# A change to a kernel

A Trainium2 kernel in Tile. Each change is traced through the code before it is run; then its result is given, and at the end why.

## The inputs

From the reference program:

~~~python
D_MODEL = 1024
BATCH = 1
SEQ = 256
DEPTH = 2
N_MIXERS = 2
N_SSM_LAYERS = (DEPTH + 1) // 2
N_ATTN_LAYERS = DEPTH // 2
SSM_WIDTH = D_MODEL
SSM_GROUP = 16
SSM_GROUPS = SSM_WIDTH // SSM_GROUP
SSM_STATE = 64
DT_MIN = 1e-3
DT_MAX = 1e-1
HEAD_DIM = 128
N_HEADS = D_MODEL // HEAD_DIM
ATTN_WIDTH = N_HEADS * HEAD_DIM
ROT_DIM = HEAD_DIM // 4
ROPE_THETA = 500000.0
MOBA_BLOCK = 256
MOBA_TOPK = 3
Q_CHUNK = 128
NORM_EPS = 1e-6
CHUNK = 64
SUB_CHUNK = 16
POOL_WIDTH = 512
POOL_GROUPS = 4
POOL_WINDOWS = (2, 4, 8, 16)
POOL_GROUP_DIM = POOL_WIDTH // POOL_GROUPS
HGRN_HEADS = 4
HGRN_EXPAND = 128
HGRN_HEAD_DIM = 128
HGRN_FORGET = HGRN_HEADS * HGRN_EXPAND
HGRN_INPUT = HGRN_HEADS * HGRN_HEAD_DIM
N_BRANCHES = 2
D_IN = POOL_WIDTH + 2 * HGRN_FORGET + 2 * HGRN_INPUT + N_BRANCHES * D_MODEL
D_FF = 2816
EPS = 1e-6
_drawn_inputs = setup_inputs
def setup_inputs(seed=0):
    out = dict(first_inputs(seed))
    for name, value in second_inputs(seed + 1).items():
        if name != "x":
            out[name + "_2"] = value
    return out
def setup_inputs(seed=0):
    import zlib
    import numpy as np
    out = dict(_drawn_inputs(seed))
    spreads = {}
    factors = {'norm_g': 5.89,
     'ssm_a_re': 8.0,
     'ssm_b_re': 3.524,
     'ssm_b_im': 3.595,
     'ssm_c_re': 3.57,
     'ssm_c_im': 3.528,
     'ssm_b_glu': 8.0,
     'attn_q_gain': 8.0,
     'attn_k_gain': 8.0,
     'lb_logits_2': 183.042,
     'hgrn_norm_2': 192.795,
     'ffn1_norm_2': 8.0,
     'ffn1_w_gate_2': 3.776,
     'ffn1_w_up_2': 3.54,
     'ffn1_w_down_2': 3.532,
     'mix_norm_2': 32.544,
     'pool_scale_2': 64.0,
     'ffn2_norm_2': 8.0,
     'ffn2_w_gate_2': 3.787,
     'ffn2_w_up_2': 3.546,
     'ffn2_w_down_2': 3.543}
    for name, (base, spread) in spreads.items():
        noise = np.random.default_rng([zlib.crc32(name.encode()), seed]).standard_normal(out[name].shape)
        drawn = base * np.exp(spread * noise) if base else spread * noise
        out[name] = __import__('jax').numpy.asarray(drawn.astype(out[name].dtype))
    for name, factor in factors.items():
        out[name] = (out[name] * factor).astype(out[name].dtype)
    return out
~~~

## The kernel

This version passes the check below. Parts that the changes do not touch are left out, as marked.

~~~python
# ... lines 1 to 4 stand in the diff
from concourse import mybir
F32 = mybir.dt.float32
F32R = mybir.dt.float32r
I32 = mybir.dt.int32
U8 = mybir.dt.uint8
AF = mybir.ActivationFunctionType
ALU = mybir.AluOpType
AX = mybir.AxisListType
PSUM = bass.MemoryType.PSUM
P = 128
T = 256
D = 1024
KC = D // P
EPS = 1e-6
NEG = -3.0e38
LARGE = -1.0e30
TAIL = 2
class Core:
    def __init__(self, tc, ctx):
        self.tc = tc
        self.nc = tc.nc
        self.const = ctx.enter_context(tc.tile_pool(name="const", bufs=1))
        self.wp = ctx.enter_context(tc.tile_pool(name="wp", bufs=4))
        self.ap = ctx.enter_context(tc.tile_pool(name="ap", bufs=1))
        self.ps = ctx.enter_context(tc.tile_pool(name="ps", bufs=4, space=PSUM))
        self.n = 0
# ... lines 31 to 36 stand in the diff
        return self.ap.tile(shape, dtype, tag="e", name=self.name(name), bufs=8)
    def f(self, shape, name, dtype=F32):
        return self.ap.tile(shape, dtype, tag="f", name=self.name(name), bufs=5)
    def big(self, shape, name, dtype=F32):
        return self.ap.tile(shape, dtype, tag="big", name=self.name(name), bufs=1)
    def s(self, shape, name, bufs=4):
        return self.ap.tile(shape, F32, tag="s", name=self.name(name), bufs=8)
    def psum(self, tag, shape, name):
        return self.ps.tile(shape, F32, tag=tag, name=self.name(name), bufs=4)
    def raw(self, src, kc, cols):
        raw = self.wp.tile([P, kc, cols], F32, tag="raw", name=self.name("raw"), bufs=3)
        self.nc.sync.dma_start(raw, src.rearrange("(c p) n -> p c n", p=P))
        return raw
    def slab(self, src, kc, cols):
        nc = self.nc
        raw = self.raw(src, kc, cols)
        hi = self.wp.tile([P, kc, cols], F32R, tag="whi", name=self.name("whi"))
        lo = self.wp.tile([P, kc, cols], F32R, tag="wlo", name=self.name("wlo"))
        nc.scalar.copy(hi, raw)
        nc.vector.tensor_tensor(lo, raw, hi.bitcast(F32), op=ALU.subtract)
# ... lines 57 to 63 left out
    def gemm(self, w, x, kc, col=0):
        acc = self.psum("ps", [P, 2, T], "g")
        for m in range(2):
            c0 = col + m * P
# ... lines 68 to 71 left out
    def gemm_tok(self, w, x, kc):
        acc = self.psum("ps", [P, 2, 256], "gt")
# ... lines 74 to 83 left out
        nc.scalar.activation(hi, x, AF.Copy, scale=g)
# ... lines 85 to 90 left out
        for _ in range(3):
# ... lines 92 to 95 left out
    def col_stats(self, sq, blocks, n):
        nc = self.nc
        st = self.psum("acc", [P, blocks, 2], "st")
# ... lines 99 to 103 left out
    def rows(self, col, blocks):
        ps = self.psum("acc", [P, blocks * P], "row")
        for b in range(blocks):
            self.nc.tensor.matmul(ps[:, b * P:(b + 1) * P], col[:, b:b + 1].broadcast_to([P, P]), self.ident,
                                  start=True, stop=True)
        return ps
    def squares(self, h):
        nc = self.nc
        a = self.f([P, 2, T], "sqa")
        nc.scalar.square(a, h[:, 0:2])
        for k in range(2, KC, 2):
            b = self.f([P, 2, T], "sqb")
            nc.scalar.square(b, h[:, k:k + 2])
            nc.vector.tensor_add(a, a, b)
        nc.vector.tensor_add(a[:, 0], a[:, 0], a[:, 1])
        return a[:, 0]
    def rstd(self, sq, half=False):
        col = self.col_stats(sq, 2, D)
        ps = self.rows(col, 2)
        r = self.ap.tile([P, T], F32, tag="rstd", name=self.name("rstd"), bufs=2)
        self.nc.vector.tensor_copy(r, ps)
        if half:
            r2 = self.ap.tile([P, T], F32, tag="rstd", name=self.name("rstd2"), bufs=2)
            self.nc.scalar.mul(r2, ps, 0.5)
            return col, r, r2
        return col, r
# ... lines 130 to 137 left out
def ffn(K, h, g, w_gate, w_up, w_down):
    nc = K.nc
    NP = w_gate.shape[1] // 256
    xg = K.normed(h, g)
    sq = K.squares(h)
    acc = [K.psum("acc", [P, 2, T], "acc") for _ in range(3)]
    hid = []
    R = None
    def down(j, mp, w, first, last):
        for m in range(2):
            for k in range(2):
                c0 = (2 * mp + m) * P
                K.mm3(acc[mp][:, m], [a[:, k, c0:c0 + P] for a in w], [hid[j][:, i, k] for i in range(2)],
                      first and m == 0 and k == 0, last and m == 1 and k == 1)
    for j in range(NP):
        wg = K.slab(w_gate[:, j * 256:(j + 1) * 256], KC, 256)
        pg = K.gemm(wg, xg, KC)
        if R is None:
            _, R, R05 = K.rstd(sq, True)
            acc.append(K.psum("acc", [P, 2, T], "acc"))
        wu = K.slab(w_up[:, j * 256:(j + 1) * 256], KC, 256)
        pu = K.gemm(wu, xg, KC)
        t = K.f([P, 2, T], "ft")
        nc.vector.tensor_tensor(t, pg, bc2(R), op=ALU.mult)
        nc.scalar.activation(t, t, AF.Silu)
# ... lines 163 to 165 left out
        hid.append(hh)
        if 1 <= j <= NP - TAIL:
            w = K.slab(w_down[(j - 1) * 256:j * 256, :], 2, D)
            for mp in range(4):
                down(j - 1, mp, w, j == 1, False)
    w = [K.slab(w_down[j * 256:(j + 1) * 256, :], 2, D) for j in range(NP - TAIL, NP)]
    for mp in range(4):
        for i, j in enumerate(range(NP - TAIL, NP)):
            down(j, mp, w[i], False, j == NP - 1)
        t = K.f([P, 2, T], "ft")
        nc.vector.tensor_tensor(t, acc[mp], bc2(R05), op=ALU.mult)
        nc.vector.tensor_add(h[:, 2 * mp:2 * mp + 2], h[:, 2 * mp:2 * mp + 2], t)
G = 64
NS = 64
CH = 16
# ... lines 181 to 421 stand in the diff
            for i in range(2):
# ... lines 423 to 459 stand in the diff
            for q in range(4):
                dst, src = y[32 * q:32 * q + 32, 2 * b:2 * b + 2, t], yy[32 * t:32 * t + 32, :, q]
                if t == q:
                    nc.scalar.copy(dst, src)
                elif (t + q) % 2:
# ... lines 465 to 478 stand in the diff
        acc = K.gemm(w, (yhi, ylo), KC)
        t = K.f([P, 2, T], "gl")
        for m in range(2):
            nc.scalar.activation(t[:, m], acc[:, m], AF.Sigmoid, bias=b_glu[:, 2 * s + m:2 * s + m + 1])
        ms = slice(2 * s, 2 * s + 2)
        V.tensor_tensor(t, t, yf[:, ms], op=ALU.mult)
        V.tensor_tensor(t, t, zf[:, ms], op=ALU.mult)
        K.split(ohi[:, ms], olo[:, ms], t)
    for s in range(4):
        w = K.slab(w_out[:, s * 256:(s + 1) * 256], KC, 256)
        acc = K.gemm(w, (ohi, olo), KC)
        for m in range(2):
            hv = h[:, 2 * s + m].rearrange("p (j t) -> p j t", t=L)
            V.tensor_tensor(hv, acc[:, m].rearrange("p (t j) -> p j t", t=L), hv, op=ALU.add)
H = 8
RH = 16
def rope_tables(K, cos_sin, gain, name):
    V = K.nc.vector
    gb = K.s([P, 2, RH], "gb")
    K.nc.gpsimd.dma_start(gb, gain[0:2 * RH].rearrange("(o a c) -> o a c", o=1, a=2).broadcast_to([P, 2, RH]))
    col = K.c([P, 1], name + "c")
    K.nc.gpsimd.dma_start(col, gain.rearrange("(p o) -> p o", o=1))
    V.memset(col[0:2 * RH], 1.0)
    tab = K.c([P, 2, 2, 2, RH], name + "t")
    for cs in range(2):
        for half in range(2):
            V.tensor_tensor(tab[:, cs, half], cos_sin[:, cs], gb[:, half][:, None, :].broadcast_to([P, 2, RH]), op=ALU.mult)
    return tab, col
def attention(K, h, g, w_in, q_rope, k_rope, w_out):
    nc = K.nc
    V = nc.vector
    xg = K.normed(h, g)
    sq = K.squares(h)
    qk = K.big([P, 2, 2, D], "qk")
# ... lines 513 to 515 left out
    v = K.e([P, 2, D], "v")
    z = K.e([P, H, T], "z")
    R = None
    for which, (dst, (tab, gcol)) in enumerate(((qT, q_rope), (kT, k_rope))):
        ss = K.s([P, 2, H], "ss")
        for s in range(4):
            w = K.slab(w_in[:, which * D + s * 256:which * D + (s + 1) * 256], KC, 256)
            acc = K.gemm_tok(w, xg, KC)
            if R is None:
                col, R = K.rstd(sq)
# ... lines 526 to 531 left out
        ms = K.s([P, 2 * H], "ms")
        V.tensor_scalar(ms, ss.rearrange("p t h -> p (t h)"), 1.0 / P, EPS, op0=ALU.mult, op1=ALU.add)
        rs = K.rsqrt(ms, 2 * H)
        x = qk[:, which]
        for tt in range(2):
# ... lines 537 to 543 left out
        V.tensor_tensor(m[0], x1, tb(0, 0), op=ALU.mult)
        V.tensor_tensor(m[1], x2, tb(1, 1), op=ALU.mult)
        V.tensor_tensor(m[2], x2, tb(0, 1), op=ALU.mult)
        V.tensor_tensor(m[3], x1, tb(1, 0), op=ALU.mult)
        V.tensor_tensor(x1, m[0], m[1], op=ALU.subtract)
        V.tensor_tensor(x2, m[2], m[3], op=ALU.add)
        for hh in range(0, H, 2):
            tp = K.psum("acc", [P, 2, 2, P], "tp")
# ... lines 552 to 557 left out
        acc = K.gemm_tok(w, xg, KC)
        for tt in range(2):
            nc.scalar.activation(v[:, tt, s * 256:(s + 1) * 256], acc[:, tt], AF.Copy, scale=col[:, tt:tt + 1])
    scale = float(P) ** -0.5
    pts = []
    for hd in range(H):
# ... lines 564 to 567 left out
        V.tensor_tensor(p, sp, causal, op=ALU.add)
# ... lines 569 to 578 left out
        tp = K.psum("acc", [P, 3 * P], "ptp")
        for i in range(3):
            nc.tensor.transpose(tp[:, i * P:(i + 1) * P], p[:, i * P:(i + 1) * P], K.ident)
        pt = K.f([P, 3 * P], "pt")
# ... lines 583 to 590 left out
    for s in range(4):
        w = K.slab(w_in[:, 3 * D + s * 256:3 * D + (s + 1) * 256], KC, 256)
        acc = K.gemm(w, xg, KC)
        zz = z[:, 2 * s:2 * s + 2]
        V.tensor_tensor(zz, acc, bc2(R), op=ALU.mult)
# ... lines 596 to 603 left out
        acc = K.gemm(w, (ohi, olo), KC)
# ... lines 605 to 608 left out
PAD = 16
def lower_bounds(K, logits):
    nc = K.nc
    V = nc.vector
# ... lines 613 to 628 left out
    V.tensor_scalar(omb, omb, 0.0, None, op0=ALU.max)
# ... lines 630 to 633 left out
        V.tensor_scalar(z, x, 0.0, LARGE, op0=ALU.is_le, op1=ALU.mult)
        V.tensor_add(out[:, i], t, z)
    return [None, out]
def hgrn_pair(K, hp, q, k, b, v, at):
    nc = K.nc
    V = nc.vector
# ... lines 640 to 642 left out
    def diag(pt, masks, lhs=None):
        ps = K.psum("acc", [P, 2, 2, P], "lv")
# ... lines 645 to 655 left out
    for n, s in enumerate((1, 2, 4, 8, 16, 32)):
        E = K.f([P, 2 * T], "E")
# ... lines 658 to 681 left out
    ps = diag(E, None)
    for i in range(2):
        nc.scalar.copy(atd[i][0:64, :, 64:P], ps[0:64, i, :, 64:P])
    ps = K.psum("acc", [P, 2, P], "cr")
# ... lines 686 to 694 left out
def hybrid(K, h, g, w_in, pool_w, pool_scale, lb, hgrn_norm, w_pool, w_hgrn, w_out):
    nc = K.nc
    V = nc.vector
    xg = K.normed(h, g)
    sq = K.squares(h)
# ... lines 700 to 711 left out
    pw = K.f([P, 4, P], "pw")
    nc.gpsimd.dma_start(pw, pool_w.rearrange("g c d -> c g d"))
    R = None
    def proj(col):
        return K.gemm(K.slab(w_in[:, col:col + 256], KC, 256), xg, KC)
    for s in range(2):
        acc = proj(512 + 256 * s)
        if R is None:
            col, R = K.rstd(sq)
        qs = q[:, 2 * s:2 * s + 2]
        V.tensor_tensor(qs, acc, bc2(R), op=ALU.mult)
        nc.scalar.activation(qs, qs, AF.Silu)
    for s in range(2):
        acc = proj(1024 + 256 * s)
        sl = slice(2 * s, 2 * s + 2)
        z, l1 = K.f([P, 2, T], "fz"), K.f([P, 2, T], "l1")
        V.tensor_tensor(z, acc, bc2(R), op=ALU.mult)
        nc.scalar.activation(l1, z, AF.Abs)
        nc.scalar.activation(l1, l1, AF.Exp, scale=-1.0)
# ... lines 731 to 750 left out
        acc = K.gemm_tok(K.slab(w_in[:, 1536 + 256 * s:1792 + 256 * s], KC, 256), xg, KC)
        for tt in range(2):
# ... lines 753 to 755 left out
    for hp in range(2):
        o = hgrn_pair(K, hp, q, k, b, v, at)
        s2 = K.f([P, 2, T], "osq")
# ... lines 759 to 762 left out
        rs = K.col_stats(s2.rearrange("p i t -> p (i t)"), 4, P)
        rp = K.rows(rs, 4)
# ... lines 765 to 769 left out
        acc = proj(256 * s)
        V.tensor_tensor(u[:, 2 * s:2 * s + 2, PAD:], acc, bc2(R), op=ALU.mult)
    for s in range(2):
        acc = proj(2048 + 256 * s)
        V.tensor_tensor(og[:, 2 * s:2 * s + 2], acc, bc2(R), op=ALU.mult)
    gt = K.big([P, 2, KC, T], "gt")
    for s in range(8):
        acc = proj(2560 + 256 * s)
        V.tensor_tensor(gt[:, s // 4, 2 * (s % 4):2 * (s % 4) + 2], acc, bc2(R), op=ALU.mult)
    nc.scalar.activation(og, og, AF.Silu)
    for hp in range(2):
        sl = slice(2 * hp, 2 * hp + 2)
# ... lines 782 to 786 left out
    for i, w in enumerate(WINDOWS):
        nxt = K.e([P, 4, PAD + T], "ws")
        sh = w // 2
        n = PAD - w + 1
        V.tensor_add(nxt[:, i:, w - 1:], prev[:, i:, w - 1:], prev[:, i:, w - 1 - sh:PAD + T - sh])
        V.scalar_tensor_tensor(dd[:, i], nxt[:, i, PAD:], 1.0 / w, u[:, i, PAD:], op0=ALU.mult, op1=ALU.subtract)
        t = K.s([P, PAD], "pe")
        V.tensor_tensor(t, nxt[:, i, PAD:2 * PAD], K.inv[:, i], op=ALU.mult)
        V.tensor_tensor(dd[:, i, 0:PAD], t, u[:, i, PAD:2 * PAD], op=ALU.subtract)
        prev = nxt
    for i in range(0, 4, 2):
        pp = K.psum("acc", [P, 2, T], "pp")
        for j in range(2):
            nc.tensor.matmul(pp[:, j], pw[:, i + j], dd[:, i + j], start=True, stop=True)
# ... lines 801 to 805 left out
    for s in range(2):
        wa = K.slab(w_pool[:, s * 512:(s + 1) * 512], 4, 512)
        wb = K.slab(w_hgrn[:, s * 512:(s + 1) * 512], 4, 512)
        for i in range(2):
            pa = K.gemm(wa, [pl[:, j] for j in range(2)], 4, 256 * i)
            pb = K.gemm(wb, [hn[:, j] for j in range(2)], 4, 256 * i)
            sl = slice(4 * s + 2 * i, 4 * s + 2 * i + 2)
            V.tensor_tensor(gt[:, 0, sl], gt[:, 0, sl], pa, op=ALU.mult)
            V.tensor_tensor(gt[:, 1, sl], gt[:, 1, sl], pb, op=ALU.mult)
            V.tensor_add(gt[:, 0, sl], gt[:, 0, sl], gt[:, 1, sl])
            K.split(mhi[:, sl], mlo[:, sl], gt[:, 0, sl])
    for s in range(4):
        acc = K.gemm(K.slab(w_out[:, s * 256:(s + 1) * 256], KC, 256), (mhi, mlo), KC)
        sl = slice(2 * s, 2 * s + 2)
# ... lines 820 to 826 stand in the diff
    for k in range(0, KC, 2):
        tp = K.psum("acc", [P, 2, 2, P], "xp")
        for i in range(2):
            for tt in range(2):
                nc.tensor.transpose(tp[:, i, tt], xt[tt][:, (k + i) * P:(k + i + 1) * P], K.ident)
        nc.vector.tensor_copy(h[:, k:k + 2], tp.rearrange("p i t c -> p i (t c)"))
    return h
def store(K, h, g, out, norm=True):
    nc = K.nc
    if norm:
        sq = K.squares(h)
        col = K.col_stats(sq, 2, D)
        xg = K.e([P, KC, T], "xg")
        for k in range(KC):
            nc.scalar.activation(xg[:, k], h[:, k], AF.Copy, scale=g[:, k:k + 1])
    else:
        xg = h
        col = K.s([P, 2], "col")
        nc.vector.memset(col, 1.0)
    ot = [K.f([P, D], "ot") for _ in range(2)]
    for k in range(0, KC, 4):
        for tt in range(2):
            tp = K.psum("acc", [P, 4, P], "op")
            for i in range(4):
                nc.tensor.transpose(tp[:, i], xg[:, k + i, tt * P:(tt + 1) * P], K.ident)
            nc.vector.tensor_scalar(ot[tt][:, k * P:(k + 4) * P], tp.rearrange("p i c -> p (i c)"), col[:, tt:tt + 1],
                                    None, op0=ALU.mult)
            nc.sync.dma_start(out[tt * P:(tt + 1) * P, k * P:(k + 4) * P], ot[tt][:, k * P:(k + 4) * P])
def constants():
    p = np.arange(P)
    masks = np.zeros((P, 7, P), np.float32)
    masks[p, 0, p] = 1
    for n in range(6):
        s = 1 << n
        first = (p // s) % 2 == 0
        masks[:, n + 1] = first[:, None] & ~first[None, :] & (p[:, None] // (2 * s) == p[None, :] // (2 * s))
    causal = np.zeros((P, 3, P), np.float32)
    causal[:, 0] = causal[:, 2] = np.where(p[None, :] <= p[:, None], 0.0, NEG)
    half = 16
    freq = np.float32(500000.0) ** (-(np.arange(half, dtype=np.float32) * np.float32(2.0)) / np.float32(32))
    ang = np.arange(T, dtype=np.float32)[:, None] * freq.astype(np.float32)[None, :]
    rope = np.stack([np.cos(ang), np.sin(ang)]).astype(np.float32).reshape(2, 2, P, half).transpose(2, 0, 1, 3)
    inv = np.zeros((P, 4, PAD), np.float32)
    for i, w in enumerate(WINDOWS):
        inv[:, i] = 1.0 / np.minimum(np.arange(1, PAD + 1), w).astype(np.float32)
    eye32 = np.tile(np.eye(32, dtype=np.float32), (4, 1))
    return {"k_ident": np.eye(P, dtype=np.float32), "k_eye32": eye32, "k_masks": masks,
            "k_causal": causal.reshape(P, 3 * P), "k_rope": np.ascontiguousarray(rope), "k_inv": inv}
ROWS = {"ssm_b_glu": 8, "ffn1_norm_2": 16, "mix_norm_2": 16, "ffn2_norm_2": 16, "pool_scale_2": 8, "hgrn_norm_2": 8,
        "final_norm_2": 8}
def body(tc, I, out, ctx, only=None):
    K = Core(tc, ctx)
    nc = K.nc
# ... lines 880 to 895 stand in the diff
        rows = K.f([n, P], "rows")
        at = 0
        for name, m in ROWS.items():
            src = I[name].rearrange("l (m p) -> (l m) p", p=P) if len(I[name].shape) == 2 else I[name].rearrange("(m p) -> m p", p=P)
            nc.gpsimd.dma_start(rows[at:at + m], src)
            at += m
        ps = K.psum("acc", [P, n], "rows")
        nc.tensor.transpose(ps, rows, K.ident[:n, :n])
        cols = K.c([P, n], "cols")
        nc.vector.tensor_copy(cols, ps)
        at = 0
        for name, m in ROWS.items():
            col[name] = cols[:, at:at + m]
            at += m
        K.masks = K.c([P, 7, P], "masks", U8)
        mf = K.f([P, 7, P], "mf")
        K.rope = K.c([P, 2, 2, 16], "rope")
        K.inv = K.c([P, 4, PAD], "inv")
        for t, name in ((mf, "masks"), (K.rope, "rope"), (K.inv, "inv")):
            nc.gpsimd.dma_start(t, I["k_" + name])
        nc.gpsimd.tensor_copy(K.masks, mf)
        K.lbs = lower_bounds(K, I["lb_logits_2"])
        K.qr = rope_tables(K, K.rope, I["attn_q_gain"][0], "qr")
        K.kr = rope_tables(K, K.rope, I["attn_k_gain"][0], "kr")
    def at(name, l, n):
        return col[name][:, l * n:(l + 1) * n]
# ... lines 922 to 930 stand in the diff
    for l in range(2):
        if on(f"ffn1_{l}"):
            ffn(K, h, at("ffn1_norm_2", l, 8), I["ffn1_w_gate_2"][l], I["ffn1_w_up_2"][l], I["ffn1_w_down_2"][l])
        if on(f"mix_{l}"):
            hybrid(K, h, at("mix_norm_2", l, 8), I["w_in_2"][l], I["pool_w_2"][l], at("pool_scale_2", l, 4), K.lbs[l],
                   at("hgrn_norm_2", l, 4), I["w_pool_proj_2"][l], I["w_hgrn_proj_2"][l], I["w_out_2"][l])
        if on(f"ffn2_{l}"):
            ffn(K, h, at("ffn2_norm_2", l, 8), I["ffn2_w_gate_2"][l], I["ffn2_w_up_2"][l], I["ffn2_w_down_2"][l])
    store(K, h, col["final_norm_2"], out[0], only is None)
def kernel(**inputs):
    import concourse.bacc as bacc
    from concourse.bass_utils import run_bass_kernel_spmd
    nc = bacc.Bacc("TRN2", target_bir_lowering=False, num_devices=1)
    arrays = {k: np.ascontiguousarray(v) for k, v in inputs.items()}
    arrays.update(constants())
    arrays = {f"in_{k}_dram": v for k, v in arrays.items()}
    aps = {k[3:-5]: nc.dram_tensor(k, v.shape, mybir.dt.from_np(v.dtype), kind="ExternalInput").ap()
           for k, v in arrays.items()}
    out = nc.dram_tensor("out_0_dram", (1, T, D), F32, kind="ExternalOutput").ap()
    with tile.TileContext(nc) as tc, ExitStack() as ctx:
# ... lines 951 to 953 left out
~~~

## The check

Each version is built for the chip and then run in the instruction-level simulator with its race detector on. The run must end, and the outputs must be finite and agree with the reference within bounds. A version can fail by a data race, a semaphore race, a deadlock, NaN or inf, wrong values, a read of memory that it has not written, or a refusal by the build. The simulator fills memory that was never written with NaN and refuses most reads of bytes that still belong to an earlier tile. Tile gives a tile its slot at its first write; tiles of one tag take their slots in the order in which the code first writes them, while other ready work may be reordered; a deadlock over slots is found when the kernel is built. The race detector takes semaphore waits and drains, with what follows from them, as order. Queue order serves between TensorE's matmuls and transposes, except in the row-tile case below; on another engine it does not order a compute instruction's write after an earlier compute instruction's read, whatever the distance. It also counts as data races, when nothing orders them, two engines on one PSUM bank and 32-partition quadrant, reads included; two matmuls from different row tiles of one tiling mode into one bank and quadrant; and two Pool instructions in which different Q7 cores both read or both write the same 16 partitions, the cores being counted from each operand's start partition. A wait on an engine's compute instruction covers its earlier compute instructions. Most reads of SBUF or PSUM bytes last written under another tensor's name are refused, padding included.

## Change 1, to the kernel above

~~~diff
--- before.py
+++ after.py
@@ -1,4 +1,4 @@
-from contextlib import ExitStack
+from contextlib import ExitStack, contextmanager
 import numpy as np
 import concourse.bass as bass
 import concourse.tile as tile
@@ -31,6 +31,12 @@
     def name(self, s):
         self.n += 1
         return f"{s}_{self.n}"
+    @contextmanager
+    def after(self, *ins):
+        with ExitStack() as st:
+            for i in ins:
+                st.enter_context(self.tc.issue_after(i.ins))
+            yield
     def c(self, shape, name, dtype=F32):
         return self.const.tile(shape, dtype, tag=name, name=name)
     def e(self, shape, name, dtype=F32):
@@ -181,241 +187,293 @@
 L = 4
 J = T // L
 NPR = G // 2
-def ssm_params(K, a_re, a_im, log_dt):
-    nc = K.nc
-    prm = K.f([NPR, 3, P], "prm")
-    nc.scalar.dma_start(prm[:, 0], a_re.rearrange("(q g) p -> q (g p)", g=2))
-    nc.scalar.dma_start(prm[:, 1], a_im.rearrange("(q g) p -> q (g p)", g=2))
-    ldt = K.s([NPR, 2], "ldt")
-    nc.scalar.dma_start(ldt, log_dt.rearrange("(q g) -> q g", g=2))
-    return prm, ldt
-def ssm_tables(K, prm, ldt, raw, cin, dsk, bx):
+def ssm(K, x, g, w_in, a_re, a_im, log_dt, b_re, b_im, c_re, c_im, d_skip, w_glu, rest, b_glu, w_out):
     nc = K.nc
     V = nc.vector
+    ws = []
+    def load():
+        s = len(ws)
+        ws.append(K.raw(w_in[:, s * 256:(s + 1) * 256], KC, 256))
+    xt = [K.f([P, D], "xt") for _ in range(2)]
+    prm = K.f([NPR, 3, P], "prm")
+    ldt = K.s([NPR, 2], "ldt")
+    nc.scalar.dma_start(prm[:, 0], a_re.rearrange("(q g) p -> q (g p)", g=2))
+    nc.sync.dma_start(xt[0], x[0:P])
+    nc.scalar.dma_start(prm[:, 1], a_im.rearrange("(q g) p -> q (g p)", g=2))
+    nc.sync.dma_start(xt[1], x[P:T])
+    nc.scalar.dma_start(ldt, log_dt.rearrange("(q g) -> q g", g=2))
+    gcol = K.c([P, 2, KC], "norm_g")
+    nc.scalar.dma_start(gcol, g.rearrange("l (m p) -> p l m", p=P))
+    load()
+    raw = K.e([P, 2, 2, NPR, CH], "bc")
+    for i, b in enumerate((b_re, b_im)):
+        nc.sync.dma_start(raw[:, 0, i], b.rearrange("(q g) p c -> (g p) q c", g=2))
+    load()
+    cin = K.e([P, 2, KC, 2, NS], "cin")
+    for i, c in enumerate((c_re, c_im)):
+        nc.sync.dma_start(cin[:, i, :, 0], c.rearrange("(m g) c p -> (g c) m p", m=KC))
+    load()
+    dsk = K.s([P, KC], "dsk")
+    nc.gpsimd.dma_start(dsk, d_skip.rearrange("(m c) -> c m", c=P))
+    bx = [K.e([P, 2, 8, L, 2 * CH], "bx") for _ in range(4)]
     for i in range(4):
         nc.gpsimd.memset(bx[i], 0.0)
     nc.gpsimd.tensor_copy(cin[:, :, :, 1], cin[:, :, :, 0])
+    cx = K.e([P, 2, NPR, 2 * CH], "cx")
+    nc.gpsimd.memset(cx, 0.0)
+    cp = [[K.wp.tile([P, 16, L, 2 * CH], F32, tag="wlo", name=K.name("cp")) for _ in range(2)] for _ in range(2)]
+    for i in range(2):
+        for hf in range(2):
+            nc.gpsimd.memset(cp[i][hf], 0.0)
     V.tensor_copy(prm[:, 2].rearrange("q (g p) -> q g p", g=2), ldt[:, :, None].broadcast_to([NPR, 2, NS]))
     pt = K.psum("acc", [P, 3, NPR], "pt")
     for i in range(3):
         nc.tensor.transpose(pt[:, i], prm[:, i], K.ident[:NPR, :NPR])
+    h = K.h
+    for k in range(0, KC, 2):
+        tp = K.psum("acc" if k < 4 else "ps", [P, 2, 2, P], "xp")
+        for i in range(2):
+            for tt in range(2):
+                nc.tensor.transpose(tp[:, i, tt], xt[tt][:, (k + i) * P:(k + i + 1) * P], K.ident)
+        nc.scalar.copy(h[:, k:k + 2], tp.rearrange("p i t c -> p i (t c)"))
+    xg = K.e([P, KC, T], "xg")
+    for k in range(KC):
+        nc.scalar.activation(xg[:, k], h[:, k], AF.Copy, scale=gcol[:, 0, k:k + 1])
+    sq = []
+    for k in range(0, KC, 4):
+        s4 = K.f([P, 4, T], "sq")
+        for i in (0, 2):
+            nc.scalar.square(s4[:, i:i + 2], h[:, k + i:k + i + 2])
+            sq.append(s4[:, i:i + 2])
+    def proj(s):
+        w = ws[s]
+        acc = K.psum("ps", [P, 2, T], "g")
+        for m in range(2):
+            for k in range(KC):
+                nc.tensor.matmul(acc[:, m], w[:, k, m * P:(m + 1) * P], xg[:, k], start=k == 0, stop=k == KC - 1)
+        return acc
+    us = [proj(0)]
     pr = K.f([P, 24, NPR], "pr")
     n = [0]
     def new():
         n[0] += 1
         return pr[:, n[0] - 1]
     lr, li, dt = new(), new(), new()
-    V.tensor_copy(pr[:, 0:3], pt)
-    t0, t1, t2 = (new() for _ in range(3))
+    t0, t1, t2, mag, em, th, r, sn, cm = (new() for _ in range(9))
+    ar, ai, fr, fi, nr, den = (new() for _ in range(6))
     MAGIC = 12582912.0
-    def horner(out, x, coef):
-        V.tensor_scalar(out, x, coef[-1], None, op0=ALU.mult)
+    apow = [K.ap.tile([P, 4, NPR], F32, tag="apow", name=K.name("apow"), bufs=4) for _ in range(4)]
+    stat = []
+    def tt(out, a, b, op=ALU.mult):
+        V.tensor_tensor(out, a, b, op=op)
+    def ts(out, a, s1, s2, op0=ALU.mult, op1=ALU.add):
+        V.tensor_scalar(out, a, s1, s2, op0=op0, op1=op1)
+    def stt(out, a, s, b, op0=ALU.mult, op1=ALU.add):
+        V.scalar_tensor_tensor(out, a, s, b, op0=op0, op1=op1)
+    def horner(out, v, coef):
+        V.tensor_scalar(out, v, coef[-1], None, op0=ALU.mult)
         for c in coef[-2::-1]:
-            V.scalar_tensor_tensor(out, out, c, x, op0=ALU.add, op1=ALU.mult)
-    def expm1(x, two, em):
-        V.tensor_scalar(x, x, 88.0, -87.0, op0=ALU.min, op1=ALU.max)
-        V.tensor_scalar(t0, x, 1.4426950408889634, MAGIC, op0=ALU.mult, op1=ALU.add)
+            yield
+            stt(out, out, c, v, ALU.add, ALU.mult)
+    def expm1(v, two):
+        ts(v, v, 88.0, -87.0, ALU.min, ALU.max)
+        yield
+        ts(t0, v, 1.4426950408889634, MAGIC)
+        yield
         V.tensor_scalar(t0, t0, -MAGIC, None, op0=ALU.add)
-        V.scalar_tensor_tensor(t1, t0, -0.693359375, x, op0=ALU.mult, op1=ALU.add)
-        V.scalar_tensor_tensor(t1, t0, 2.12194440054690583e-4, t1, op0=ALU.mult, op1=ALU.add)
-        horner(em, t1, [1.0, 1 / 2, 1 / 6, 1 / 24, 1 / 120, 1 / 720, 1 / 5040, 1 / 40320])
-        V.tensor_scalar(two.bitcast(I32), t0, 127.0, 8388608.0, op0=ALU.add, op1=ALU.mult)
-    mag, em, th, r, sn, cm = (new() for _ in range(6))
-    expm1(dt, t2, em)
-    V.scalar_tensor_tensor(dt, em, 1.0, t2, op0=ALU.add, op1=ALU.mult)
-    V.tensor_tensor(mag, lr, dt, op=ALU.mult)
-    expm1(mag, t2, em)
-    V.scalar_tensor_tensor(mag, em, 1.0, t2, op0=ALU.add, op1=ALU.mult)
-    V.tensor_tensor(em, em, t2, op=ALU.mult)
-    V.scalar_tensor_tensor(em, t2, -1.0, em, op0=ALU.add, op1=ALU.add)
-    V.tensor_tensor(th, li, dt, op=ALU.mult)
-    V.tensor_scalar(t0, th, 0.15915494309189535, MAGIC, op0=ALU.mult, op1=ALU.add)
-    V.tensor_scalar(t0, t0, -MAGIC, None, op0=ALU.add)
-    V.scalar_tensor_tensor(r, t0, -6.28125, th, op0=ALU.mult, op1=ALU.add)
-    V.scalar_tensor_tensor(r, t0, -0.0019350051879882812, r, op0=ALU.mult, op1=ALU.add)
-    V.scalar_tensor_tensor(r, t0, -3.0199159819842837e-07, r, op0=ALU.mult, op1=ALU.add)
-    V.tensor_scalar(r, r, 0.5, None, op0=ALU.mult)
-    V.tensor_tensor(t0, r, r, op=ALU.mult)
-    fact = [float(np.prod(np.arange(1.0, n + 1))) for n in range(16)]
-    horner(t1, t0, [(-1.0) ** n / fact[2 * n + 1] for n in range(1, 7)])
-    V.scalar_tensor_tensor(sn, t1, 1.0, r, op0=ALU.add, op1=ALU.mult)
-    horner(t2, t0, [(-1.0) ** n / fact[2 * n] for n in range(1, 8)])
-    V.tensor_scalar(t2, t2, 1.0, 2.0, op0=ALU.add, op1=ALU.mult)
-    ar, ai = new(), new()
-    V.tensor_tensor(t1, t2, sn, op=ALU.mult)
-    V.tensor_tensor(ai, t1, mag, op=ALU.mult)
-    V.tensor_tensor(t1, sn, sn, op=ALU.mult)
-    V.scalar_tensor_tensor(cm, t1, -2.0, mag, op0=ALU.mult, op1=ALU.mult)
-    V.tensor_add(ar, mag, cm)
-    fr, fi, nr, den = (new() for _ in range(4))
-    V.tensor_add(nr, em, cm)
-    V.tensor_tensor(t0, lr, lr, op=ALU.mult)
-    V.tensor_tensor(t1, li, li, op=ALU.mult)
-    V.tensor_add(den, t0, t1)
-    V.reciprocal(den, den)
-    V.tensor_tensor(t0, nr, lr, op=ALU.mult)
-    V.tensor_tensor(t1, ai, li, op=ALU.mult)
-    V.tensor_add(t0, t0, t1)
-    V.tensor_tensor(fr, t0, den, op=ALU.mult)
-    V.tensor_tensor(t0, ai, lr, op=ALU.mult)
-    V.tensor_tensor(t1, nr, li, op=ALU.mult)
-    V.tensor_tensor(t0, t0, t1, op=ALU.subtract)
-    V.tensor_tensor(fi, t0, den, op=ALU.mult)
-    apow = []
-    wr, wi = ar, ai
-    for i in range(4):
-        pw = K.ap.tile([P, 4, NPR], F32, tag="apow", name=K.name("apow"), bufs=4)
-        nr_, ni_ = pw[:, 0], pw[:, 3]
-        V.tensor_tensor(t0, wr, wr, op=ALU.mult)
-        V.tensor_tensor(t1, wi, wi, op=ALU.mult)
-        V.tensor_tensor(ni_, wr, wi, op=ALU.mult)
-        V.tensor_tensor(nr_, t0, t1, op=ALU.subtract)
-        V.tensor_scalar(ni_, ni_, 2.0, None, op0=ALU.mult)
-        V.tensor_copy(pw[:, 1], nr_)
-        V.tensor_scalar(pw[:, 2], ni_, -1.0, None, op0=ALU.mult)
-        apow.append(pw)
-        wr, wi = nr_, ni_
-    def cmul(out, x, zr, zi):
+        yield
+        stt(t1, t0, -0.693359375, v)
+        yield
+        stt(t1, t0, 2.12194440054690583e-4, t1)
+        yield
+        yield from horner(em, t1, [1.0, 1 / 2, 1 / 6, 1 / 24, 1 / 120, 1 / 720, 1 / 5040, 1 / 40320])
+        ts(two.bitcast(I32), t0, 127.0, 8388608.0, ALU.add, ALU.mult)
+    def powers():
+        V.tensor_copy(pr[:, 0:3], pt)
+        yield
+        yield from expm1(dt, t2)
+        yield
+        stt(dt, em, 1.0, t2, ALU.add, ALU.mult)
+        yield
+        tt(mag, lr, dt)
+        tt(th, li, dt)
+        yield
+        yield from expm1(mag, t2)
+        yield
+        stt(mag, em, 1.0, t2, ALU.add, ALU.mult)
+        tt(em, em, t2)
+        ts(t0, th, 0.15915494309189535, MAGIC)
+        yield
+        stt(em, t2, -1.0, em, ALU.add, ALU.add)
+        V.tensor_scalar(t0, t0, -MAGIC, None, op0=ALU.add)
+        yield
+        stt(r, t0, -6.28125, th)
+        yield
+        stt(r, t0, -0.0019350051879882812, r)
+        yield
+        stt(r, t0, -3.0199159819842837e-07, r)
+        yield
+        V.tensor_scalar(r, r, 0.5, None, op0=ALU.mult)
+        yield
+        tt(t0, r, r)
+        yield
+        fact = [float(np.prod(np.arange(1.0, i + 1))) for i in range(16)]
+        for _ in zip(horner(t1, t0, [(-1.0) ** i / fact[2 * i + 1] for i in range(1, 7)]),
+                     horner(t2, t0, [(-1.0) ** i / fact[2 * i] for i in range(1, 7)])):
+            yield
+        yield
+        stt(sn, t1, 1.0, r, ALU.add, ALU.mult)
+        ts(t2, t2, 1.0, 2.0, ALU.add, ALU.mult)
+        yield
+        tt(t1, t2, sn)
+        tt(t2, sn, sn)
+        tt(den, lr, lr)
+        tt(ai, t1, mag)
+        stt(cm, t2, -2.0, mag, ALU.mult, ALU.mult)
+        tt(t0, li, li)
+        tt(ar, mag, cm, ALU.add)
+        tt(nr, em, cm, ALU.add)
+        tt(den, den, t0, ALU.add)
+        tt(t2, ai, li)
+        V.reciprocal(den, den)
+        tt(t1, nr, lr)
+        tt(t0, ai, lr)
+        tt(t1, t1, t2, ALU.add)
+        tt(t2, nr, li)
+        tt(fr, t1, den)
+        tt(t0, t0, t2, ALU.subtract)
+        yield
+        tt(fi, t0, den)
+    def squarings():
+        wr, wi = ar, ai
+        for i in range(4):
+            pw = apow[i]
+            tt(t0, wr, wr)
+            tt(t1, wi, wi)
+            tt(pw[:, 3], wr, wi)
+            tt(pw[:, 0], t0, t1, ALU.subtract)
+            V.tensor_scalar(pw[:, 3], pw[:, 3], 2.0, None, op0=ALU.mult)
+            V.tensor_copy(pw[:, 1], pw[:, 0])
+            V.tensor_scalar(pw[:, 2], pw[:, 3], -1.0, None, op0=ALU.mult)
+            wr, wi = pw[:, 0], pw[:, 3]
+    def norm():
+        V.tensor_add(sq[0], sq[0], sq[1])
+        yield
+        V.tensor_add(sq[2], sq[2], sq[3])
+        yield
+        V.tensor_add(sq[0], sq[0], sq[2])
+        yield
+        V.tensor_add(sq[0][:, 0], sq[0][:, 0], sq[0][:, 1])
+        yield
+        st = K.psum("acc", [P, 2, 2], "st")
+        for i in range(2):
+            nc.tensor.matmul(st[:, i], sq[0][:, 0, i * P:(i + 1) * P], K.ones[:, 0:2], start=True, stop=True)
+        ms = K.s([P, 2], "ms")
+        V.tensor_scalar(ms, st[:, :, 0], 1.0 / D, EPS, op0=ALU.mult, op1=ALU.add)
+        yield
+        y, a = K.s([P, 2], "rs"), K.s([P, 2], "ra")
+        V.tensor_scalar(y.bitcast(I32), ms.bitcast(I32), -0.5, 1597463007.0, op0=ALU.mult, op1=ALU.add)
+        yield
+        for _ in range(3):
+            tt(a, ms, y)
+            yield
+            stt(a, a, -0.5, y, ALU.mult, ALU.mult)
+            yield
+            stt(y, a, 1.5, y, ALU.add, ALU.mult)
+            yield
+        rp = K.rows(y, 2)
+        R = K.ap.tile([P, T], F32, tag="rstd", name=K.name("rstd"), bufs=2)
+        V.tensor_copy(R, rp)
+        stat.append(R)
+    pw = powers()
+    for _ in range(34):
+        next(pw)
+    nm = norm()
+    for _ in pw:
+        next(nm, None)
+    for _ in nm:
+        pass
+    R = stat[0]
+    for i in range(2):
+        for m0 in range(0, KC, 4):
+            ct = K.psum("acc", [P, 4, P], "ct")
+            for m in range(4):
+                nc.tensor.transpose(ct[:, m], cin[:, i, m0 + m], K.ident)
+            for gg in range(2):
+                s = slice(gg * NS, (gg + 1) * NS)
+                nc.scalar.copy(raw[s, 1, i, 4 * m0:4 * m0 + 16],
+                               ct[s].rearrange("p m (q g c) -> p (m q) g c", g=2, c=CH)[:, :, gg])
+    def cmul(out, v, zr, zi):
         m1, m2 = K.f([P, 2, NPR, CH], "m1"), K.f([P, 2, NPR, CH], "m2")
-        br, bi = (z[:, None, :, None].broadcast_to([P, 2, NPR, CH]) for z in (zr, zi))
-        V.tensor_tensor(m1, x, br, op=ALU.mult)
-        V.tensor_tensor(m2, x, bi, op=ALU.mult)
+        br, bi = (c[:, None, :, None].broadcast_to([P, 2, NPR, CH]) for c in (zr, zi))
+        V.tensor_tensor(m1, v, br, op=ALU.mult)
+        V.tensor_tensor(m2, v, bi, op=ALU.mult)
         V.tensor_tensor(out[:, 0], m1[:, 0], m2[:, 1], op=ALU.subtract)
         V.tensor_tensor(out[:, 1], m1[:, 1], m2[:, 0], op=ALU.add)
     bp = K.big([P, 2, L, NPR, CH], "bp")
     def spread(t):
         for i in range(2):
             for q8 in range(4):
-                for g in range(2):
-                    s = slice(g * NS, (g + 1) * NS)
-                    nc.scalar.copy(bx[q8][s, i, :, t, g * CH:(g + 1) * CH], bp[s, i, t, q8 * 8:q8 * 8 + 8])
+                for gg in range(2):
+                    s = slice(gg * NS, (gg + 1) * NS)
+                    nc.scalar.copy(bx[q8][s, i, :, t, gg * CH:(gg + 1) * CH], bp[s, i, t, q8 * 8:q8 * 8 + 8])
+    def perm(ap):
+        return ap.rearrange("p (j t) -> p t j", t=L)
+    u2 = K.e([P, KC, 4, J], "u2")
+    def evac_u(s):
+        u = K.f([P, 2, L, J], "u")
+        for m in range(2):
+            V.tensor_tensor(u[:, m], perm(us[s][:, m]), perm(R), op=ALU.mult)
+        for t in range(L):
+            for q in range(4):
+                src, dst = u[32 * q:32 * q + 32, :, t], u2[32 * t:32 * t + 32, 2 * s:2 * s + 2, q]
+                if t == q or s == 3 and (t + q) % 2:
+                    nc.scalar.copy(dst, src)
+                else:
+                    nc.sync.dma_start(dst, src)
     cmul(bp[:, :, 3], raw[:, 0], fr, fi)
+    squarings()
     spread(3)
-    for t in (2, 1, 0):
-        cmul(bp[:, :, t], bp[:, :, t + 1], ar, ai)
-        spread(t)
-    cx = K.e([P, 2, NPR, 2 * CH], "cx")
-    nc.gpsimd.memset(cx, 0.0)
-    for i in range(2):
-        for m0 in range(0, KC, 4):
-            ct = K.psum("acc", [P, 4, P], "ct")
-            for m in range(4):
-                nc.tensor.transpose(ct[:, m], cin[:, i, m0 + m], K.ident)
-            for g in range(2):
-                s = slice(g * NS, (g + 1) * NS)
-                nc.scalar.copy(raw[s, 1, i, 4 * m0:4 * m0 + 16],
-                               ct[s].rearrange("p m (q g c) -> p (m q) g c", g=2, c=CH)[:, :, g])
-    for i in range(2):
-        for g in range(2):
-            s = slice(g * NS, (g + 1) * NS)
-            nc.scalar.mul(cx[s, i, :, g * CH:(g + 1) * CH], raw[s, 1, i], 1.0 - 2.0 * i)
+    evac_u(0)
+    load()
+    us.append(proj(1))
+    cmul(bp[:, :, 2], bp[:, :, 3], ar, ai)
+    spread(2)
+    us.append(proj(2))
+    evac_u(1)
+    load()
+    cmul(bp[:, :, 1], bp[:, :, 2], ar, ai)
+    spread(1)
+    us.append(proj(3))
+    evac_u(2)
+    load()
+    cmul(bp[:, :, 0], bp[:, :, 1], ar, ai)
+    spread(0)
     vt = [[K.wp.tile([P, 16, P], F32, tag="whi", name=K.name("vt")) for _ in range(2)] for _ in range(2)]
     for m in range(KC):
+        if m == 2:
+            evac_u(3)
+            load()
         for i in range(2):
             vp = K.psum("acc", [P, 4, P], "vp")
             for q in range(4):
                 nc.tensor.transpose(vp[:, q], bx[m // 2][:, i, 4 * (m % 2) + q].rearrange("p t c -> p (t c)"), K.ident)
             nc.scalar.copy(vt[i][m // 4][:, 4 * (m % 4):4 * (m % 4) + 4], vp)
-    def within():
-        ks = []
-        for hf in range(2):
-            kps = K.psum("acc", [P, 4, L, 2 * CH], "kps")
-            for m in range(4 * hf, 4 * hf + 4):
-                for q in range(4):
-                    for i in range(2):
-                        nc.tensor.matmul(kps[32 * q:32 * q + 32, m % 4], cx[:, i, 4 * m + q], bx[m // 2][:, i, 4 * (m % 2) + q],
-                                         start=i == 0, stop=i == 1)
-            k = K.f([P, 4, 7, 2 * CH], "ks")
-            nc.gpsimd.memset(k[:, :, 4:7], 0.0)
-            nc.scalar.copy(k[:, :, 0:3], kps[:, :, 0:3])
-            for m in range(4):
-                V.scalar_tensor_tensor(k[:, m, 3], K.eye32, dsk[:, 4 * hf + m:4 * hf + m + 1], kps[:, m, 3],
-                                       op0=ALU.mult, op1=ALU.add)
-            ks.append(k)
-        tz = [K.e([P, 4, 4, L, 2 * CH], "tz") for _ in range(2)]
-        for m in range(KC):
-            tp = K.psum("acc", [P, L, P], "tp")
-            kf = ks[m // 4][:, m % 4].rearrange("p a c -> p (a c)")
-            for t in range(L):
-                nc.tensor.transpose(tp[:, t], kf[:, 32 * (3 - t):32 * (3 - t) + P], K.ident)
-            nc.scalar.copy(tz[m // 4][:, m % 4].rearrange("p q t c -> p t q c"), tp.rearrange("p t (q c) -> p t q c", q=4))
-        return tz
-    def read_out():
-        cp = [[K.wp.tile([P, 16, L, 2 * CH], F32, tag="wlo", name=K.name("cp")) for _ in range(2)] for _ in range(2)]
-        for i in range(2):
-            for h in range(2):
-                nc.gpsimd.memset(cp[i][h], 0.0)
-        cur, nxt = raw[:, 1], raw[:, 0]
-        for t in range(L):
-            cmul(nxt, cur, ar, ai)
-            for i in range(2):
-                for h in range(2):
-                    for g in range(2):
-                        s = slice(g * NS, (g + 1) * NS)
-                        nc.scalar.mul(cp[i][h][s, :, t, g * CH:(g + 1) * CH], nxt[s, i, h * 16:h * 16 + 16], 1.0 - 2.0 * i)
-            cur, nxt = nxt, cur
-        return cp
-    return apow, vt, within, read_out
-def ssm(K, h, g, w_in, prm, b_re, b_im, c_re, c_im, d_skip, w_glu, rest, b_glu, w_out):
-    nc = K.nc
-    V = nc.vector
-    ws = []
-    def load(n):
-        for _ in range(n):
-            s = len(ws)
-            ws.append(K.raw(w_in[:, s * 256:(s + 1) * 256], KC, 256))
-    load(1)
-    raw = K.e([P, 2, 2, NPR, CH], "bc")
-    for i, b in enumerate((b_re, b_im)):
-        nc.sync.dma_start(raw[:, 0, i], b.rearrange("(q g) p c -> (g p) q c", g=2))
-    load(1)
-    cin = K.e([P, 2, KC, 2, NS], "cin")
-    for i, c in enumerate((c_re, c_im)):
-        nc.sync.dma_start(cin[:, i, :, 0], c.rearrange("(m g) c p -> (g c) m p", m=KC))
-    dsk = K.s([P, KC], "dsk")
-    nc.gpsimd.dma_start(dsk, d_skip.rearrange("(m c) -> c m", c=P))
-    load(1)
-    xg = K.e([P, KC, T], "xg")
-    for k in range(KC):
-        nc.scalar.activation(xg[:, k], h[:, k], AF.Copy, scale=g[:, k:k + 1])
-    _, R = K.rstd(K.squares(h))
-    bx = [K.e([P, 2, 8, L, 2 * CH], "bx") for _ in range(4)]
-    apow, vt, within, read_out = ssm_tables(K, *prm, raw, cin, dsk, bx)
-    u2 = K.e([P, KC, 4, J], "u2")
-    def perm(ap):
-        return ap.rearrange("p (j t) -> p t j", t=L)
-    def proj(s):
-        if s >= len(ws):
-            load(1)
-        w = ws[s]
-        acc = K.psum("ps", [P, 2, T], "g")
-        for m in range(2):
-            for k in range(KC):
-                nc.tensor.matmul(acc[:, m], w[:, k, m * P:(m + 1) * P], xg[:, k], start=k == 0, stop=k == KC - 1)
-        return acc
-    for s in range(4):
-        acc = proj(s)
-        u = K.f([P, 2, L, J], "u")
-        for m in range(2):
-            V.tensor_tensor(u[:, m], perm(acc[:, m]), perm(R), op=ALU.mult)
-        for t in range(L):
-            for q in range(4):
-                src, dst = u[32 * q:32 * q + 32, :, t], u2[32 * t:32 * t + 32, 2 * s:2 * s + 2, q]
-                if t == q:
-                    nc.scalar.copy(dst, src)
-                else:
-                    nc.sync.dma_start(dst, src)
-    cp = read_out()
+    for i in range(2):
+        for gg in range(2):
+            s = slice(gg * NS, (gg + 1) * NS)
+            nc.scalar.mul(cx[s, i, :, gg * CH:(gg + 1) * CH], raw[s, 1, i], 1.0 - 2.0 * i)
     S = K.big([P, J + 1, 2, NPR], "S")
     nc.gpsimd.memset(S[:, 0], 0.0)
-    def step(out, a, x, v):
-        n, w = x.shape[1], x.shape[3]
+    def step(out, a, v, add):
+        n, w = v.shape[1], v.shape[3]
         m1, m2 = (K.f([P, n, 2, w], "m") if n > 1 else K.s([P, n, 2, w], "m") for _ in range(2))
         br, bi = (c[:, None, :, :].broadcast_to([P, n, 2, w]) for c in (a[:, 0:2], a[:, 2:4]))
-        V.tensor_tensor(m1, x, br, op=ALU.mult)
-        V.tensor_tensor(m2, x[:, :, ::-1], bi, op=ALU.mult)
-        V.tensor_add(m1, m1, v)
+        V.tensor_tensor(m1, v, br, op=ALU.mult)
+        V.tensor_tensor(m2, v[:, :, ::-1], bi, op=ALU.mult)
+        V.tensor_add(m1, m1, add)
         V.tensor_add(out, m1, m2)
+    cur, nxt = raw[:, 1], raw[:, 0]
     for m in range(KC):
         vps = K.psum("acc", [P, 4, 2, J], "vps")
         for q in range(4):
@@ -423,37 +481,64 @@
                 nc.tensor.matmul(vps[:, q, i], vt[i][m // 4][:, 4 * (m % 4) + q], u2[:, m, q], start=True, stop=True)
         for i in range(2):
             nc.scalar.copy(S[:, 1:, i, 4 * m:4 * m + 4].rearrange("p j q -> p q j"), vps[:, :, i])
-        if m % 2:
+        if m % 2 == 0:
+            t = m // 2
+            cmul(nxt, cur, ar, ai)
+            for i in range(2):
+                for hf in range(2):
+                    for gg in range(2):
+                        s = slice(gg * NS, (gg + 1) * NS)
+                        nc.scalar.mul(cp[i][hf][s, :, t, gg * CH:(gg + 1) * CH], nxt[s, i, hf * 16:hf * 16 + 16],
+                                      1.0 - 2.0 * i)
+            cur, nxt = nxt, cur
+        else:
             ps = slice(4 * m - 4, 4 * m + 4)
             a4, a8 = apow[1][:, :, ps], apow[2][:, :, ps]
             step(S[:, 2::2, :, ps], a4, S[:, 1::2, :, ps], S[:, 2::2, :, ps])
             step(S[:, 4::4, :, ps], a8, S[:, 2::4, :, ps], S[:, 4::4, :, ps])
+    ks = []
+    for hf in range(2):
+        kps = K.psum("acc", [P, 4, L, 2 * CH], "kps")
+        for m in range(4 * hf, 4 * hf + 4):
+            for q in range(4):
+                for i in range(2):
+                    nc.tensor.matmul(kps[32 * q:32 * q + 32, m % 4], cx[:, i, 4 * m + q], bx[m // 2][:, i, 4 * (m % 2) + q],
+                                     start=i == 0, stop=i == 1)
+        k = K.f([P, 4, 7, 2 * CH], "ks")
+        nc.gpsimd.memset(k[:, :, 4:7], 0.0)
+        nc.scalar.copy(k[:, :, 0:3], kps[:, :, 0:3])
+        for m in range(4):
+            V.scalar_tensor_tensor(k[:, m, 3], K.eye32, dsk[:, 4 * hf + m:4 * hf + m + 1], kps[:, m, 3],
+                                   op0=ALU.mult, op1=ALU.add)
+        ks.append(k)
     for j in range(0, J, 4):
         step(S[:, j + 4:j + 5], apow[3], S[:, j:j + 1], S[:, j + 4:j + 5])
-    tz = within()
-    z = K.e([P, KC, L, J], "z")
+    tz = [K.e([P, 4, 4, L, 2 * CH], "tz") for _ in range(2)]
+    for m in range(KC):
+        tp = K.psum("acc", [P, L, P], "tp")
+        kf = ks[m // 4][:, m % 4].rearrange("p a c -> p (a c)")
+        for t in range(L):
+            nc.tensor.transpose(tp[:, t], kf[:, 32 * (3 - t):32 * (3 - t) + P], K.ident)
+        nc.scalar.copy(tz[m // 4][:, m % 4].rearrange("p q t c -> p t q c"), tp.rearrange("p t (q c) -> p t q c", q=4))
     yps = [K.psum("acc", [P, 8, J], "yps") for _ in range(4)]
     for b in range(4):
         for q in range(8):
             m = 2 * b + q // 4
             nc.tensor.matmul(yps[b][:, q], tz[m // 4][:, m % 4, q % 4], u2[:, m, q % 4], start=q == 0, stop=False)
-    for s in range(4, 8):
-        acc = proj(s)
-        for m in range(2):
-            zz = z[:, 2 * (s - 4) + m]
-            V.tensor_tensor(zz, perm(acc[:, m]), perm(R), op=ALU.mult)
-    nc.scalar.activation(z, z, AF.Silu)
     y = K.e([P, KC, L, J], "y")
-    for b in range(4):
+    z = K.e([P, KC, L, J], "z")
+    def post(b):
         ps = slice(8 * b, 8 * b + 8)
         a4, a8 = apow[1][:, :, ps], apow[2][:, :, ps]
         step(S[:, 2:J:4, :, ps], a8, S[:, 0:J:4, :, ps], S[:, 2:J:4, :, ps])
         step(S[:, 1:J:2, :, ps], a4, S[:, 0:J:2, :, ps], S[:, 1:J:2, :, ps])
+    def read(b):
         for q in range(8):
             for i in range(2):
                 pr = 8 * b + q
                 nc.tensor.matmul(yps[b][:, q], cp[i][pr // 16][:, pr % 16], S[:, 0:J, i, pr],
                                  start=False, stop=q == 7 and i == 1)
+    def leave(b):
         yy = K.f([P, 2, 4, J], "yy")
         nc.scalar.activation(yy, yps[b].rearrange("p (m q) j -> p m q j", m=2), AF.Gelu_apprx_tanh)
         for t in range(L):
@@ -465,14 +550,37 @@
                     V.tensor_copy(dst, src)
                 else:
                     nc.sync.dma_start(dst, src)
-    rest()
-    b_glu = b_glu()
-    yhi, ylo = K.e([P, KC, T], "yhi", F32R), K.e([P, KC, T], "ylo", F32R)
-    yf = y.rearrange("p m t j -> p m (t j)")
-    for b in range(4):
+    def parts(b):
         s = slice(2 * b, 2 * b + 2)
         K.split(yhi[:, s], ylo[:, s], yf[:, s])
+    yf = y.rearrange("p m t j -> p m (t j)")
     zf = z.rearrange("p m t j -> p m (t j)")
+    yhi, ylo = K.e([P, KC, T], "yhi", F32R), K.e([P, KC, T], "ylo", F32R)
+    gacc = {4: proj(4)}
+    post(0)
+    post(1)
+    read(0)
+    leave(0)
+    read(1)
+    leave(1)
+    post(2)
+    parts(0)
+    read(2)
+    leave(2)
+    post(3)
+    parts(1)
+    read(3)
+    leave(3)
+    parts(2)
+    load()
+    for s in range(4, 8):
+        acc = gacc[4] if s == 4 else proj(s)
+        for m in range(2):
+            V.tensor_tensor(z[:, 2 * (s - 4) + m], perm(acc[:, m]), perm(R), op=ALU.mult)
+    parts(3)
+    nc.scalar.activation(z, z, AF.Silu)
+    yield gcol
+    b_glu = b_glu()
     ohi, olo = K.e([P, KC, T], "ohi", F32R), K.e([P, KC, T], "olo", F32R)
     for s in range(4):
         w = K.slab(w_glu[:, s * 256:(s + 1) * 256], KC, 256)
@@ -820,7 +928,7 @@
         V.tensor_tensor(h[:, sl], acc, h[:, sl], op=ALU.add)
 def load_x(K, x):
     nc = K.nc
-    h = K.c([P, KC, T], "h")
+    h = K.h
     xt = [K.f([P, D], "xt") for _ in range(2)]
     for tt in range(2):
         nc.sync.dma_start(xt[tt], x[tt * P:(tt + 1) * P])
@@ -880,16 +988,11 @@
     K.causal = I["k_causal"]
     K.ident = K.c([P, P], "ident")
     nc.sync.dma_start(K.ident, I["k_ident"])
-    params = None
-    if only in (None, "ssm"):
-        params = ssm_params(K, I["ssm_a_re"][0], I["ssm_a_im"][0], I["ssm_log_dt"][0])
-    h = load_x(K, I["x"][0])
-    norm_g = K.c([P, 2, KC], "norm_g")
-    nc.scalar.dma_start(norm_g, I["norm_g"].rearrange("l (m p) -> p l m", p=P))
+    K.h = h = K.c([P, KC, T], "h")
+    K.ones = K.c([P, 2], "ones")
+    nc.vector.memset(K.ones, 1.0)
     K.eye32 = K.c([P, 32], "eye32")
     nc.gpsimd.dma_start(K.eye32, I["k_eye32"])
-    K.ones = K.c([P, 2], "ones")
-    nc.vector.memset(K.ones, 1.0)
     col = {}
     def rest():
         n = sum(ROWS.values())
@@ -922,9 +1025,18 @@
     def on(name):
         return only is None or only == name
     if on("ssm"):
-        ssm(K, h, norm_g[:, 0], I["ssm_w_in"][0], params, I["ssm_b_re"][0], I["ssm_b_im"][0], I["ssm_c_re"][0],
-            I["ssm_c_im"][0], I["ssm_d"][0], I["ssm_w_glu"][0], rest, lambda: col["ssm_b_glu"], I["ssm_w_out"][0])
+        first = ssm(K, I["x"][0], I["norm_g"], *[I["ssm_" + k][0] for k in
+                    ("w_in", "a_re", "a_im", "log_dt", "b_re", "b_im", "c_re", "c_im", "d", "w_glu")], rest,
+                    lambda: col["ssm_b_glu"], I["ssm_w_out"][0])
+        with tc.manual_schedule():
+            norm_g = next(first)
+            rest()
+        for _ in first:
+            pass
     else:
+        load_x(K, I["x"][0])
+        norm_g = K.c([P, 2, KC], "norm_g")
+        nc.scalar.dma_start(norm_g, I["norm_g"].rearrange("l (m p) -> p l m", p=P))
         rest()
     if on("attn"):
         attention(K, h, norm_g[:, 1], I["attn_w_in"][0], K.qr, K.kr, I["attn_w_out"][0])
~~~

### Trace

1. Hunks in order.
 - Import plus `Core.after`: a context manager, with no use in the printed lines.
 - `ssm_params`, `ssm_tables` and the old `ssm` merge into one generator `ssm`. It touches tags "f" (xt, prm, sq, pr, m1/m2, u, ks, yy), "e" (bc, cin, bx x4, cx, xg, u2, tz x2, y, z, yhi, ylo), "raw", "whi" (vt), "wlo" (cp), "big" (bp, S), "s", "apow" and "rstd", and PSUM "acc" and "ps". The scalar chain becomes the generators `powers` and `norm`, interleaved by `next`.
 - S loop: `cmul(nxt, cur, ar, ai)` and the cp writes move into even m. `kps`, `tz`, `post`, `read`, `leave` and `parts` are resequenced.
 - `load_x` and `body`: `K.h`, `K.ones` and `eye32` move. `ssm` runs to `yield gcol`, then `rest()`, inside `tc.manual_schedule()`.

2. Slots of "f" (5), taking code order as the schedule. prm, xt0 and xt1 take 3, the two `sq` tiles make 5, and `pr` is sixth. Its first write is `V.tensor_copy(pr[:, 0:3], pt)`. prm's last readers are the three transposes into `pt`, issued earlier, so a slot frees. The xt tiles end at the xp transposes and the sq tiles at the `st` matmuls at the latest, both before the first `cmul`. From then on `pr` plus m1, m2 and u are in use, and each later one releases in order. This closes.

3. Slots of "e" (8). bc, cin, four bx, cx and xg are 8. u2 is ninth, first written in `evac_u(0)`; cin's last reads are the `ct` transposes before it. tz comes after the last use of bc (the cp writes at m=6) and of bx and cx (`kps`). Then xg, u2, tz x2, y, yhi, ylo and z make at most 8, with tz and u2 already finished by the first yps matmuls. This closes.

4. "raw" (3): ws0, ws1 and ws2 are loaded. ws3 follows `proj(0)`, ws4 follows `proj(1)`, ws5 follows `proj(2)`, and ws6 follows `proj(3)`. ws7 comes after `gacc = {4: proj(4)}`. Every reader that frees a slot is written before the load that needs it.

5. PSUM. "acc": pt, xp, xp and st take four. rp is fifth, and pt was read in the first step of `powers`. The four yps take all four slots after the last `tp` copy, and nothing asks for "acc" until `rest()`, after `leave(3)`. "ps": two xp, then proj 0 to 3. proj(2) takes a slot freed by a `nc.scalar.copy(h...)`, and `evac_u` frees the others. "big": bp's last read is `spread(0)`, before `nc.gpsimd.memset(S[:, 0], 0.0)`. No cycle appears.

6. Does `for _ in range(34): next(pw)` run past the end? The first copy gives 1 yield. `expm1` has 5 yields plus 7 from an eight-coefficient `horner`, which is 12; one more reaches 14. After dt: 15. After mag and th: 16. The second `expm1`: 28, then 29. After mag, em and t0: 30. After em and t0: 31. The three `r` reductions: 32, 33, 34. It stops at the 34th with the generator alive. The remaining steps interleave with `norm`, and `for _ in nm` drains it before `stat[0]`. `R` exists.

7. Does every scalar formula survive the generator form? `horner` is
 `V.tensor_scalar(out, v, coef[-1], ...)`, then `for c in coef[-2::-1]: yield; stt(out, out, c, v, ALU.add, ALU.mult)`. With `yield from`, exhaustion issues the last `stt`, so both `expm1` calls are whole.
 The sine and cosine are driven by `for _ in zip(horner(t1, ...), horner(t2, ...)): yield`. Each list has six coefficients (`range(1, 7)`), hence five `stt` each.
 Round 1: both issue their `tensor_scalar` and stop at a yield. Round 2: both issue `stt` number 1. Round 5: both issue number 4. Round 6: `zip` calls the first generator, which issues `stt` number 5 and raises StopIteration. `zip` ends there without calling the second.
 The `t2` generator is left suspended before its fifth `stt`, the one with c = -1/2. When it is dropped, GeneratorExit is raised at the yield and issues nothing.

8. Does a later line make up for it? Next come `stt(sn, t1, 1.0, r, ...)` and `ts(t2, t2, 1.0, 2.0, ALU.add, ALU.mult)`. The second expects t2 = v(-1/2 + v(1/24 - ...)) with v = r². It holds v(1/24 - v/720 + ...) instead. So 2cos(r) becomes 2(1 + v/24 - ...). Shortening the cosine list from seven terms to six costs only about r^14/14!, some 6e-9 at r = π/2; the dropped -1/2 is first order in v. After that nothing rewrites t2 before `tt(t1, t2, sn)`, whose t1 goes into `tt(ai, t1, mag)`.

9. Size of the effect. cm comes from sn², so ar = mag·cos θ stays right, while ai = 2·sn·c'·mag with c' near 1 or above. Then |a|²/mag² = 1 + 4s²(c'² - cos² r), where s = sin r. At θ = π/2: c' is about 1.025 and the ratio is about 2.1. At θ = π: v = 2.467, c' is about 1.09, the ratio is about 5.8, and |a| is about 2.4·mag. A stable pole becomes a growing one.

10. Propagation. `squarings` builds a², a⁴, a⁸ and a¹⁶ from ar and ai. `for j in range(0, J, 4): step(..., apow[3], ...)` applies a¹⁶ sixteen times: 2.4^256 is about e^224, against the fp32 limit near e^88. Decay reduces this by mag^256. With step sizes between 1e-3 and 1e-1, a frequency that reaches θ near π at a small step has little decay to set against it. S then passes the fp32 limit, the complex step subtracts infinities through the negated part `pw[:, 2]`, and NaN appears. Even finite values past 1e19 would overflow in later `squares` calls. The draws of `ssm_a_im` are not printed. If all angles were tiny, the result would be finite and wrong instead. The argument reduction by 2π in `t0` and `r` indicates that angles of a turn or more are expected.

11. Remaining places. cp: memset on Pool, then ScalarE block writes, and `read` comes after all four t (m = 0, 2, 4, 6). raw[:, 1] is read for `cx` before the m=0 loop; cur/nxt first write raw[:, 0], whose last reader was the t=3 `cmul`. raw[:, 1] is overwritten at m=2, after those reads. S rows: the odd-m steps work on pairs filled by m-1 and m, and `post(b)` precedes `read(b)`. u2 is filled for all s before the vps loop. No missing writer is found.

12. Weighing. Slots, banks and write orders close in the printed lines. One fault is certain on every schedule: `zip` discards the last Horner step of the cosine, so the imaginary part of every transition is wrong. With angles of order π the recurrence grows past fp32 in 256 tokens, so non-finite values are the expected first symptom; finite wrong values are the alternative if the frequencies are small.

Verdict before the run: it produces NaN or inf (chance of passing: 4 in 100).

### Result

The version produced NaN or inf.

~~~text
NonfiniteError: m_134_980 has 3 nonfinite elements, 0.03662109375%
~~~

## Trying a fix

Step 7 found this fault. The 3 nonfinite elements are 0.03662109375% of 8192, that is 128 partitions by 64: the `K.s([P, n, 2, w], "m")` tile at n = 1, w = 32. `m_134_980` thus belongs to the `apow[3]` recurrence. Both `horner` generators must reach their fifth `stt`.

~~~diff
--- before.py
+++ after.py
@@ -319,8 +319,10 @@
         yield
         fact = [float(np.prod(np.arange(1.0, i + 1))) for i in range(16)]
-        for _ in zip(horner(t1, t0, [(-1.0) ** i / fact[2 * i + 1] for i in range(1, 7)]),
-                     horner(t2, t0, [(-1.0) ** i / fact[2 * i] for i in range(1, 7)])):
+        sine = horner(t1, t0, [(-1.0) ** i / fact[2 * i + 1] for i in range(1, 7)])
+        cosine = horner(t2, t0, [(-1.0) ** i / fact[2 * i] for i in range(1, 7)])
+        for _ in range(6):
+            next(sine, None)
+            next(cosine, None)
             yield
-        yield
         stt(sn, t1, 1.0, r, ALU.add, ALU.mult)
         ts(t2, t2, 1.0, 2.0, ALU.add, ALU.mult)
~~~

Six rounds issue one `tensor_scalar` and five `stt` for each list, so `t2` receives the -1/2 term and the poles keep their magnitude. The six yields equal the former five plus one, so the interleaving with `norm` and the count of 34 stay. No tile is added. The remaining risk is a race or a wrong value that the NaN stopped the run from reaching, in `post`, `read`, `leave` or `rest()`; the printed orders there look sound. Chance of passing: 86 in 100.

The patched version passed the check.

The pass confirms that the lost `stt` was the whole of what the check saw, and that the check finds no race or wrong value behind it in `post`, `read`, `leave` and `rest()`; the patched version was not run on a chip. The patch cures the fault. It keeps the alternation of the two series and the six yields, adds no order and gives up nothing. The printed lines show no other place to mend.

## Why change 1 failed

The rule is Python's, visible in the code: `zip` ends when one generator is exhausted and does not advance those after it, and `horner` issues its last `stt` only on the `next` after its last yield. Before the change `horner` was a plain loop that ran to its end inside each call, so no caller could leave it short. A chip would be harmed too: the instruction is absent from the program, whatever the timing.

The trace in hindsight. Step 7 decided it by counting the rounds of `zip`; steps 8 to 10 carried the lost term into growth of the state. Recounted: 34 yields up to the third reduction of `r`, ratios of about 2.1 at θ = π/2 and 5.8 at θ = π, and 2.4^256 near e^224 all hold. Step 10 rested on unprinted draws of `ssm_a_im`; the result settles its doubt between non-finite and finite wrong values. The checker stopped at a temporary of the serial loop, ahead of the `squares` calls also named there. The pass of the patched version bears out steps 2 to 5 and 11, which found no second fault.

To carry over. When straight-line instruction emission is turned into generators that issue work after their last yield, count the `next` calls each one receives: `zip` over equally long generators leaves the final instruction of every generator but the first unissued.
